# A change to a kernel

A Trainium2 kernel in raw Bass. Each change is traced through the code before it is run; then its result is given, and at the end why.

## The inputs

From the reference program:

~~~python
D_MODEL = 2048
BATCH = 1
SEQ = 256
DEPTH = 1
D_MIX = D_MODEL
HG_DK = 128
HG_DV = 128
HG_WIDTH = D_MIX // 2
HG_HEADS = HG_WIDTH // HG_DV
HG_QK = HG_HEADS * HG_DK
GDN_DK = 128
GDN_DV = 128
GDN_WIDTH = D_MIX - HG_WIDTH
GDN_HEADS = GDN_WIDTH // GDN_DV
GDN_QK = GDN_HEADS * GDN_DK
CONV_K = 4
CHUNK = 64
D_FF = 4 * D_MODEL
N_MOD = 6
EPS = 1e-6
HG_COLS = 2 * HG_QK + 2 * HG_WIDTH
GDN_CONV_CH = 2 * GDN_QK + GDN_WIDTH
GDN_COLS = GDN_CONV_CH + GDN_WIDTH + 2 * GDN_HEADS
IN_COLS = HG_COLS + GDN_COLS
D_CONV = D_MODEL // 2
CONV_WIDTH = 3
N_HEADS = 16
N_KV_HEADS = 4
HEAD_DIM = 64
D_ATTN = N_HEADS * HEAD_DIM
D_KV = N_KV_HEADS * HEAD_DIM
WINDOW = 128
BLOCK = 128
ROPE_THETA = 10000.0
N_BRANCH = 2
D_FF_2 = 5632
SPLIT_SIZES = (D_CONV, D_CONV, D_CONV, D_ATTN, D_KV, D_KV, D_MODEL, D_MODEL)
SPLIT_POINTS = tuple(int(p) for p in np.cumsum(SPLIT_SIZES)[:-1])
D_IN_PROJ = int(sum(SPLIT_SIZES))
_drawn_inputs = setup_inputs
def setup_inputs(seed=0):
    out = dict(first_inputs(seed))
    for name, value in second_inputs(seed + 1).items():
        if name != "x":
            out[name + "_2"] = value
    return out
def setup_inputs(seed=0):
    import zlib
    import numpy as np
    out = dict(_drawn_inputs(seed))
    spreads = {}
    factors = {'post_mix_norm': 2.689,
     'pre_ffn_norm': 2.752,
     'post_ffn_norm': 2.962,
     'hg_norm': 3.445,
     'gdn_norm': 4.327,
     'norm_mix_g_2': 3.163,
     'b_gate_2': 8.0,
     'sink_logits_2': 64.0,
     'norm_ffn_g_2': 15.54,
     'ffn_conv_b_2': 15.13,
     'norm_final_g_2': 7.946}
    for name, (base, spread) in spreads.items():
        noise = np.random.default_rng([zlib.crc32(name.encode()), seed]).standard_normal(out[name].shape)
        drawn = base * np.exp(spread * noise) if base else spread * noise
        out[name] = __import__('jax').numpy.asarray(drawn.astype(out[name].dtype))
    for name, factor in factors.items():
        out[name] = (out[name] * factor).astype(out[name].dtype)
    return out
~~~

## The kernel

This version passes the check below. Parts that the changes do not touch are left out, as marked.

~~~python
from contextlib import ExitStack
import numpy as np
import concourse.bass as bass
from concourse import mybir
F32 = mybir.dt.float32
F32R = mybir.dt.float32r
U32 = mybir.dt.uint32
ALU = mybir.AluOpType
ACT = mybir.ActivationFunctionType
AX = mybir.AxisListType
P = 128
SEQ = 256
NT = SEQ // P
D = 2048
KT = D // P
CH = 512
PK = 2
# ... lines 18 to 23 stand in the diff
EARLY_AT = [(c, 2 * q + j) for q in range(4) for c in range(3) for j in range(2)]
HEADS = 8
GH = 4
GROUPS = HEADS // GH
UN = GH * NT
LEVELS = 7
HALF = P // 2
EPS = 1e-6
LOWEST = -87.0
FF1 = 4 * D
FF2 = 5632
AH, AKV, AD = 16, 4, 64
HG_COLS = 4096
CONV_COLS = 3072
C_ID = 0
C_UP = C_ID + P
# ... lines 40 to 44 left out
ROW_TILES = [
    [("c", KT), ("pre_mix", KT), ("pre_ffn", KT), ("mix2", KT), ("ffn2", KT), ("lb", 2 * HEADS), ("conv_a", 24),
# ... lines 47 to 95 left out
KEPT = {_x[0]: (PAIR_OF[_n], PAIR_OF[:_n + 1].count(PAIR_OF[_n])) for _n, _x in enumerate(CHUNKS)}
def ada_steps():
# ... lines 98 to 104 left out
    assert len(shift) == len(scale) == len(gate) == 2 * KT
# ... lines 106 to 109 left out
GDN_TILES = (["q", "k", "v", "sq", "sk", "grow", "beta", "kk", "qk", "kt", "vt", "p0"]
             + [f"{x}{n}" for n in range(1, LEVELS) for x in ("p", "mod", "xp", "px")
                if (n, x) != (LEVELS - 1, "xp") and (x != "mod" or n == LEVELS - 2)]
# ... lines 113 to 119 left out
TWO_STEPS = sum(_n for _x, _c, _n in SECOND)
TWO_AT, TWO_END, CHUNK_AT = [], {}, {}
for _k, (_x, _c, _n) in enumerate(SECOND):
    TWO_AT += [(_k, _j) for _j in range(_n)]
    TWO_END[len(TWO_AT) - 1] = _k
    CHUNK_AT[(_x, _c)] = _k
# ... lines 126 to 128 left out
TURN_STEP = {_n + 4: SECOND[_k][1] for _n, _k in TWO_END.items() if SECOND[_k][0] == "oo"}
TILE = {}
# ... lines 131 to 139 left out
_number("mod", ["t0", "t1", "t2", "t3"])
_number("gs", ["ab", "abt", "g"])
for _k in range(GROUPS):
    _number(f"gdn{_k}", GDN_TILES)
for _k in range(GROUPS):
    _number(f"hg{_k}", HG_TILES)
# ... lines 146 to 157 left out
def two_blocks(nc, ins, consts, out, probe=None):
    a = ins
    with ExitStack() as ctx:
        def sem(name):
            return ctx.enter_context(nc.semaphore(name))
# ... lines 163 to 170 left out
        early = [at(f"early{n}", [4, CH], 80 + 8 * n if n < 4 else 125 + 8 * n) for n in range(EARLY)]
        early_first = [at(f"early_first{n}", [4, CH], 32 + 8 * (n - 4)) if n >= 4 else early[n] for n in range(EARLY)]
        w_hi = at("w_hi", [RAW, PK, CH], 16, F32R)
        w_lo = at("w_lo", [RAW, PK, CH], 32, F32R)
        op_a = [at("op_a_hi", [KT, SEQ], 48, F32R), at("op_a_lo", [KT, SEQ], 64, F32R)]
        op_b = [[at(f"op_b{n}{x}", [KT // 2, SEQ], 80 + 16 * n + 8 * k, F32R) for k, x in enumerate(("_hi", "_lo"))]
# ... lines 177 to 180 left out
        ones = at("ones", [P], 124.5)
        X = at("X", [NT, D], 125)
        acc = at("acc", [2, D], 141)
# ... lines 184 to 191 left out
        X_T = at("X_T", [KT, SEQ], 173)
# ... lines 193 to 196 left out
        XO = at("XO", [NT, D], 189)
# ... lines 198 to 202 left out
        ab_raw = at("ab_raw", [KT, 16], 194)
        ab_hi = at("ab_hi", [KT, 16], 195, F32R)
        ab_lo = at("ab_lo", [KT, 16], 196, F32R)
# ... lines 206 to 213 left out
        op_c = [at("op_c_hi", [KT, SEQ], 141, F32R), at("op_c_lo", [KT, SEQ], 157, F32R)]
# ... lines 215 to 235 left out
        used = [0]
        def tiny(n):
            used[0] += n
            assert used[0] <= 256
            return small[:, used[0] - n:used[0]]
        c_act, scale_m, shift_m, scale_f, shift_f = (tiny(KT) for _ in range(5))
        lb, one_lb, tmp16 = tiny(HEADS), tiny(HEADS), tiny(KT)
# ... lines 243 to 261 left out
            return bank[:, 2 * n:2 * n + 2, :]
        def side(n):
            if TILE[("mod", 0, "t0")] <= n <= TILE[("gs", 0, "g")]:
                return 0
            return (n + (n >= TILE[("op1", 0, "t0")]) + (n >= TILE[("op3", 0, "t0")])) % 2
        def half(n):
            return bank[:, 6:8, :] if side(n) == 0 else bank[:, 4:6, :]
        def flat(n):
            return half(n).rearrange("p b n -> p (b n)")
        loaded = sem("loaded")
        rows_zeroed = sem("rows_zeroed")
        x_landed = sem("x_landed")
        late = sem("late")
        ab_landed = sem("ab_landed")
        landed = [sem(f"landed{n}") for n in range(RAW)]
        ada_landed = [sem(f"ada_landed{n}") for n in range(2)]
# ... lines 278 to 283 stand in the diff
        taken = [sem(f"pair{n}_taken") for n in range(3)]
        made = sem("made")
        ones_set = sem("ones_set")
        act_step = sem("act_step")
        dve_step = sem("dve_step")
        cols_ready = sem("cols_ready")
        c_floor = sem("c_floor")
        c_exp = sem("c_exp")
        lb_sub = sem("lb_sub")
        lb_exp = sem("lb_exp")
        mod_ready = sem("mod_ready")
        norm_src = sem("norm_src")
        rms_raw = sem("rms_raw")
        xn_ready = sem("xn_ready")
        h32_ready = sem("h32_ready")
        op_hi = sem("op_hi")
# ... lines 300 to 314 left out
                                            "es", "pv")}
        gate = {n: sem("gate_" + n) for n in ("e", "m", "made", "hi", "lo")}
        f2 = {n: sem("f2_" + n) for n in ("made", "cva", "cvg", "e", "h", "hi", "lo", "sum")}
        fin = {n: sem("fin_" + n) for n in ("out", "rest")}
        block = ctx.enter_context(nc.Block())
        class Steps:
            def __init__(self, eng, s):
                self.eng, self.s, self.n = eng, s, 0
            def link(self, ins):
                ins.then_inc(self.s, 1)
                self.n += 1
                self.eng.wait_ge(self.s, self.n)
            def mark(self, ins):
                ins.then_inc(self.s, 1)
                self.n += 1
            def wait(self):
# ... lines 331 to 336 stand in the diff
            raw_landed(act, s, j)
            if isinstance(g, int) and g + gj < RAW:
                pass
            else:
                act.wait_ge(w_used, g + gj - RAW + 1)
            nc.scalar.activation(w_hi[:, gj % RAW], raw[:, j % RAW], ACT.Copy).then_inc(hi_ready, 1)
        def split_lo(dve, g, gj, j):
            dve.wait_ge(hi_ready, g + gj + 1)
            nc.vector.tensor_tensor(w_lo[:, gj % RAW], raw[:, j % RAW], w_hi[:, gj % RAW].bitcast(F32),
                                    ALU.subtract).then_inc(lo_ready, 1)
        def piece(pe, g, gj, hi, lo, kt, where, first, last):
            s = gj % RAW
            pe.wait_ge(hi_ready, g + gj + 1)
            for k in range(PK):
                for t in range(NT):
# ... lines 352 to 355 left out
            for k in range(PK):
                for t in range(NT):
                    mm = nc.tensor.matmul(where[:, t], hi(kt + k, slice(t * P, (t + 1) * P)), w_lo[:, s, k],
                                          start=False, stop=last and k == PK - 1)
            mm.then_inc(w_used, 1)
# ... lines 361 to 369 left out
        def load(sp, s, j, src):
            sp.dma_start(raw[:, j % RAW], src).then_inc(landed[j % RAW], 16)
# ... lines 372 to 380 left out
        KP = KT // PK
# ... lines 382 to 395 left out
        row_src = {
            "c": a["c"][0].rearrange("(r n) -> r n", n=P),
            "pre_mix": a["pre_mix_norm"][0].rearrange("(r n) -> r n", n=P),
            "pre_ffn": a["pre_ffn_norm"][0].rearrange("(r n) -> r n", n=P),
            "mix2": a["norm_mix_g_2"][0].rearrange("(r n) -> r n", n=P),
            "ffn2": a["norm_ffn_g_2"][0].rearrange("(r n) -> r n", n=P),
            "lb": a["hg_lb_logits"].rearrange("a h n -> (a h) n"),
            "conv_a": a["conv_a_w_2"][0].rearrange("k (r n) -> (k r) n", n=P),
            "hg_norm": a["hg_norm"],
            "gdn_norm": a["gdn_norm"],
            "gdn_conv": a["gdn_conv_w"][0].rearrange("k (r n) -> (k r) n", n=P),
            "ffn_conv0": a["ffn_conv_w_2"][0, 0].rearrange("(r n) -> r n", n=P),
            "ffn_conv1": a["ffn_conv_w_2"][0, 1].rearrange("(r n) -> r n", n=P),
            "ffn_conv2": a["ffn_conv_w_2"][0, 2].rearrange("(r n) -> r n", n=P),
            "ffn_bias": a["ffn_conv_b_2"][0].rearrange("(r n) -> r n", n=P),
# ... lines 411 to 417 stand in the diff
            c = ADA_COLS[k // (2 * KT)] + h * 2 * CH
            return w_ada[kt * P:(kt + 1) * P, c:c + 2 * CH]
        def win_piece(n):
            if n < EARLY_STEPS:
                c, k = EARLY_AT[n]
                return w_piece(w_in, PK * k, CHUNKS[c][1])
            if n < GEMM["out"]:
                return w_piece(w_in, PK * (n % KP), CHUNKS[n // KP][1])
            m = n - GEMM["out"]
            return w_piece(w_out, PK * (m % 4) + (KT // 2 if m < 16 else 0), CH * (m // 4 % 4))
        @block.sync
        def _(sp):
            def load_w(name, sn, gn, j, src):
                sp.wait_ge(lo_ready, gn + j - RAW + 1)
                load(sp, sn, j, src)
            sp.dma_start(table[:], consts).then_inc(loaded, 16)
            sp.wait_ge(rows_zeroed, 1)
            for r, tile in enumerate(ROW_TILES):
                k = 0
                for name, n in tile:
                    sp.dma_start(rows[k:k + n, r], row_src[name]).then_inc(loaded, 16)
                    k += n
            sp.dma_start(a_log, bcast(a["gdn_a_log"][0], HEADS)).then_inc(loaded, 16)
            sp.dma_start(dt_b, bcast(a["gdn_dt_bias"][0], HEADS)).then_inc(loaded, 16)
            sp.dma_start(sink, bcast(a["sink_logits_2"][0], AH)).then_inc(loaded, 16)
            sp.dma_start(X[:], x_in).then_inc(x_landed, 16)
            sp.dma_start(ab_raw[:], w_in[:, HG_COLS + 4096:HG_COLS + 4112].rearrange("(k p) n -> p k n", p=P)) \
                .then_inc(ab_landed, 16)
# ... lines 446 to 452 stand in the diff
                sp.dma_start(early_at(n)[:], w_ada[4 * P * r:4 * P * (r + 1), c0:c0 + CH].rearrange("(k p) n -> p k n", p=P)) \
                    .then_inc(early_landed[n % EARLY], 16)
            def load_in(n):
                if n >= RAW:
                    sp.wait_ge(lo_ready, n - RAW + 1)
                load(sp, 0, n, win_piece(n))
            for n in range(32):
                load_early(n)
                for m in EARLY_LOADS.get(n, ()):
                    load_in(m)
            def load_ada(k, dst):
                sp.wait_ge(ada_used, ADA_BASE + k - 1)
                sp.dma_start(dst[:, k % 2], ada_piece(k)).then_inc(ada_landed[k % 2], 16)
            for n in range(EARLY_DONE - RAW, STEPS):
                if n + RAW < STEPS:
# ... lines 468 to 470 left out
                if n == GEMM["out"]:
                    sp.wait_ge(w_used, GEMM["out"])
                    sp.dma_start(X0[:], x_in).then_inc(x_landed, 16)
                if n == HG_FIRST + GROUPS * HG_STAGES + 2:
                    sp.wait_ge(hg["lo"], GROUPS)
                    sp.dma_start(gate_rows[:, 0], bcast(a["b_ada"][0, 2 * D:3 * D], D)).then_inc(late, 16)
                    sp.dma_start(gate_rows[:, 1], bcast(a["post_mix_norm"][0], D)).then_inc(late, 16)
# ... lines 478 to 480 left out
            sp.wait_ge(norm_src, NT)
            sp.dma_start(gate_rows_f[:, 0], bcast(a["b_ada"][0, 5 * D:6 * D], D)).then_inc(late, 16)
            sp.dma_start(gate_rows_f[:, 1], bcast(a["post_ffn_norm"][0], D)).then_inc(late, 16)
            a0 = 3 * 2 * KT
            for k in range(a0, a0 + 2):
                load_ada(k, ada_raw_f)
            def ffn_loads(i):
                si = s - 8 + 16 * i
                for k in range(KP):
                    load_w("ffn", si, si, k, w_piece(w_ff1, PK * k, CH * i))
                    if k in (4, 5):
                        h = k - 4
                        sp.wait_ge(ada_used, ADA_BASE + a0 + 2 * i + h - 1)
                        r = w_ada[i * P:(i + 1) * P, :] if isinstance(i, int) else w_ada[bass.ds(i * P, P), :]
                        sp.dma_start(ada_raw_f[:, h], r[:, 5 * D + 2 * CH * h:5 * D + 2 * CH * (h + 1)]) \
# ... lines 496 to 499 left out
            with sp.Fori(1, FF1 // CH) as i:
# ... lines 501 to 505 left out
            def gate_bias(n):
                b = a["b_gate_2"][0]
                for x in range(2):
                    sp.dma_start(gbias[n % 2][:, x], bcast(b[D * x + CH * n:D * x + CH * (n + 1)], CH)).then_inc(late, 16)
            for n in range(TWO_STEPS):
                load_w("two", g, g, n, two_piece(n))
                if n == CONV_STEP - 2:
                    sp.wait_ge(att["lo"], 2)
                    gate_bias(0)
                    gate_bias(1)
                for m in (2, 3):
                    if n == 8 * CHUNK_AT[("zb", 1)] + 8 + 24 * (m - 2) + 6:
                        sp.wait_ge(taken[CHUNK_AT[("zb", m - 2)] % 2], two_uses(CHUNK_AT[("zb", m - 2)]) + 1)
# ... lines 519 to 523 left out
            with sp.Fori(1, FF2 // CH) as i:
# ... lines 525 to 531 left out
            sp.dma_start(fin_norm[:], bcast(a["norm_final_g_2"], D)).then_inc(late, 16)
# ... lines 533 to 535 left out
            for h in range(2):
                for t, s in ((0, fin["out"]), (1, fin["rest"])):
                    part = slice(D // 2 * h, D // 2 * (h + 1))
                    sp.wait_ge(s, h + 1)
                    sp.dma_start(o_out[:, t, part], XO[:, t, part]).then_inc(stored, 16)
            sp.wait_ge(stored, 16 * 2 * NT)
        @block.tensor
        def _(pe):
            reader = [None, None]
            def tile_free(n):
                if reader[side(n)] is not None:
                    pe.wait_ge(*reader[side(n)])
            def tile_done(mm, n, s, value):
                mm.then_inc(made, 1)
                reader[side(n)] = (s, value)
            def units(n, fn, s, value, count=UN):
                tile_free(n)
                for u in range(count):
                    mm = fn(u, flat(n)[:, u * P:(u + 1) * P])
                tile_done(mm, n, s, value)
            def turned(o, src):
                return nc.tensor.transpose(o, src, ident)
            def mul(o, l, r):
                return nc.tensor.matmul(o, l, r, start=True, stop=True)
            pe.wait_ge(loaded, N_LOADED)
            n = TILE[("rows", 0, "rows")]
            units(n, lambda u, o: turned(o, rows[:, u]), cols_ready, 1, 7)
            def column_sums(n, src, done):
                tile_free(n)
# ... lines 565 to 577 stand in the diff
                n = TILE[("op0", 0, f"t{q}")]
# ... lines 579 to 584 stand in the diff
                units(n, lambda u, o: turned(o, XN[:, u % NT, (4 * q + u // NT) * P:(4 * q + u // NT + 1) * P]),
                      h32_ready, 4 + q + 1)
            def turn_rows(k, q):
                n = TILE[(f"op{k}", 0, f"t{q}")]
                units(n, lambda u, o: turned(o, X[:, u % NT, (4 * q + u // NT) * P:(4 * q + u // NT + 1) * P]),
                      op_lo, 4 * k + q + 1)
            def first_chunk(g, where, k):
                if k == 3:
                    pe.wait_ge(op_lo, 15)
                for j in range(KP):
                    if k == 1 and j == 1:
                        turn_normed(3)
                    if k == 3 and j == 2:
                        pe.wait_ge(taken[SECOND_LAST % 2], two_uses(SECOND_LAST) + 1)
                        turn_rows(3, 3)
                    pe.wait_ge(op_lo, 4 * k + j // 2 + 1)
# ... lines 601 to 603 left out
            QF, KF, VF, E, GM, MT, QK, CT, X_, XT, PP, VB, KG, QD = gd_t
# ... lines 605 to 609 left out
            def decay_stages():
# ... lines 611 to 614 left out
                tile_free(n)
                for kt in range(KT):
# ... lines 617 to 619 left out
                    mm = nc.tensor.matmul(o, ab_lo[:, kt], op_a[0][:, kt], start=False, stop=kt == KT - 1)
                tile_done(mm, n, gd["abt"], 1)
# ... lines 622 to 624 left out
                tile_free(n)
                for t in range(NT):
                    mm = nc.tensor.transpose(flat(n)[:, t * 16:(t + 1) * 16], abt[0:16, t * P:(t + 1) * P], ident[0:16, 0:16])
                tile_done(mm, n, gd["ab"], 1)
# ... lines 629 to 634 left out
                tile_free(n)
                for t in range(NT):
                    mm = mul(flat(n)[:, t * HEADS:(t + 1) * HEADS], upper, log_a[:, t])
                tile_done(mm, n, gd["g"], 1)
                yield
                yield
            def gdn_stages(g):
# ... lines 642 to 651 left out
                def square_sums(x):
                    W("sq", x + 1, 2)
                    n, src = T(("sq", "sk")[x]), [CT, X_][x]
                    tile_free(n)
                    for b in range(2):
                        mm = mul(half(n)[:, b], ones[:], src[:, 4 * b:4 * b + 4].rearrange("p u n -> p (u n)"))
                    tile_done(mm, n, gd["lnp"], 2 * g + x + 1)
# ... lines 659 to 674 left out
                units(T("kk"), lambda u, o: mul(o, KF[:, u], QD[:, u]), gd["kk"], g + 1)
                units(T("qk"), lambda u, o: mul(o, KF[:, u], QF[:, u]), gd["qk"], g + 1)
# ... lines 677 to 685 left out
                for lev in range(1, LEVELS - 1):
# ... lines 687 to 689 left out
                    units(T(f"p{lev}"), lambda u, o: mul(o, ct[:, u], X_[:, u]), gd["p"], (LEVELS - 1) * g + lev)
                    if lev == LEVELS - 2:
                        pe.wait_ge(ada_used, ADA_BASE + 2 * KT * (g + 1))
# ... lines 693 to 695 left out
                    units(T(f"xp{lev}"), lambda u, o: mul(o, XT[:, u], PP[:, u]), gd["xx"], (LEVELS - 2) * g + lev)
                    units(T(f"px{lev}"), lambda u, o: mul(o, PP[:, u], XT[:, u]), gd["x"], LEVELS * g + lev + 1)
# ... lines 698 to 701 left out
                units(T(f"p{lev}"), lambda u, o: mul(o[HALF:, :HALF], CT[:HALF, u, HALF:], X_[:HALF, u, :HALF]),
# ... lines 703 to 705 left out
                units(T(f"px{lev}"), lambda u, o: mul(o[:HALF, HALF:], PP[HALF:, u, :HALF], XT[HALF:, u, HALF:]),
# ... lines 707 to 710 left out
                units(T("u"), lambda u, o: mul(o, XT[:, u], VB[:, u]), gd["u"], g + 1)
                W("kg")
                units(T("wt"), lambda j, o: mul(o, KG[:, j], XT[:, NT * j + 1]), gd["wt"], g + 1, GH)
                yield
                W("u")
                units(T("s1"), lambda j, o: mul(o, KG[:, GH + j], PP[:, NT * j]), gd["s1"], g + 1, GH)
# ... lines 717 to 719 left out
                units(T("ws"), lambda j, o: mul(o, E[:, j], E[:, GH + j]), gd["vn"], g + 1, GH)
# ... lines 721 to 724 left out
                def gd_out(u, o):
                    j, t = u // NT, u % NT
                    mm = nc.tensor.matmul(o, QK[:, u], PP[:, u], start=True, stop=t == 0)
                    if t == 1:
                        mm = nc.tensor.matmul(o, QD[:, j], E[:, GH + j], start=False, stop=True)
                    return mm
# ... lines 731 to 736 left out
            def hg_stages(g):
# ... lines 738 to 744 left out
                for lev in range(LEVELS):
                    pe.wait_ge(hg["qe"], LEVELS * g + lev + 1)
                    pe.wait_ge(hg["ke"], LEVELS * g + lev + 1)
                    if lev < LEVELS - 1:
                        units(T(f"lev{lev}"), lambda u, o: mul(o, KE[lev % 2][:, u], QE[lev % 2][:, u]),
                              hg["pred"], (LEVELS + 1) * g + lev + 1)
                    else:
                        units(T(f"lev{lev}"), lambda u, o: mul(o[:HALF, HALF:], KE0[:, u, :HALF], QE0[:, u, HALF:]),
                              hg["pred"], (LEVELS + 1) * g + lev + 1)
                    yield
                units(T("diag"), lambda u, o: mul(o, K[:, u], Q[:, u]), hg["pred"], (LEVELS + 1) * (g + 1))
# ... lines 756 to 762 left out
                units(T("s1"), lambda j, o: mul(o, KE0[:, GH + j], i_in(NT * j)), hg["s1"], g + 1, GH)
# ... lines 764 to 767 left out
                def hg_out(u, o):
                    j, t = u // NT, u % NT
                    mm = nc.tensor.matmul(o, A[:, u], i_in(u), start=True, stop=t == 0)
                    if t == 1:
                        mm = nc.tensor.matmul(o, QE0[:, j], QE0[:, GH + j], start=False, stop=True)
                    return mm
# ... lines 774 to 779 left out
            def gate_sums(name, q, src, ada, done, halves=(0, 1)):
                pe.wait_ge(ada_used, ada)
                for h in halves:
                    n = TILE[(name, 0, q + str(h))]
                    tile_free(n)
                    for b in range(2):
                        mm = mul(half(n)[:, b], ones[:], src[:, (2 * h + b) * CH:(2 * h + b + 1) * CH])
                    tile_done(mm, n, gt_ready, done + h)
            def stages():
                for _ in range(FIRST - 9):
                    yield
                yield from decay_stages()
                yield
                yield
                for g in range(GROUPS):
                    yield from gdn_stages(g)
                for g in range(GROUPS):
                    yield from hg_stages(g)
                for _ in range(GT_STEP - HG_FIRST - GROUPS * HG_STAGES):
                    yield
                gate_sums("gt", "m", acc_w, ADA_BASE + 6 * KT, 1)
            stage = stages()
            hi, lo = of(op_a)
            for n in range(STEPS):
                if n < EARLY_STEPS:
# ... lines 805 to 814 stand in the diff
                    c, k = n // KP, n % KP
                    if k == 0:
                        pe.wait_ge(taken[c % 2], PAIR_OF[:c].count(c % 2))
                    piece(pe, 0, n, hi, lo, PK * k, pair(c % 2), k == 0, k == KP - 1)
                else:
                    c, k = (n - GEMM["out"]) // 4, n % 4
                    if k == 0:
                        pe.wait_ge(taken[c % 2], USES["out"][c % 2] + c // 2)
                    if k == 0 and c % 4 == 0:
                        s = gd if c < 4 else hg
                        pe.wait_ge(s["hi"], GROUPS)
                        pe.wait_ge(s["lo"], GROUPS)
                    piece(pe, 0, n, *of_b(8 if c < 4 else 0), PK * k, pair(c % 2), k == 0, k == 3)
                next(stage, None)
            next(stage, None)
            for q in range(3):
                turn_normed(q)
            u_ff = USES["ffn"]
            def turn_block(src, s):
                for kt in range(4):
                    for t in range(NT):
                        mm = turned(flat(0)[:, kt * SEQ + t * P:kt * SEQ + (t + 1) * P], src[:, t, kt * P:(kt + 1) * P])
                mm.then_inc(s, 1)
            def up(i, g):
                pe.wait_ge(taken[2], u_ff[2] + i - 1)
                chunk(pe, g, 0, of(op_a), KT, pair(2))
# ... lines 841 to 869 left out
            gate_sums("gt2", "f", acc_f, ADA_BASE + 8 * KT, 3, (0,))
            down(FF1 // CH - 1, g0 + 248, 0, begin=lambda: gate_sums("gt2", "f", acc_f, ADA_BASE + 8 * KT, 3, (1,)))
# ... lines 872 to 875 left out
            def attention_stages():
# ... lines 877 to 887 left out
                for b in range(8):
                    kv, t = b // 2, b % 2
                    n = TILE[("att", 0, f"sc{b}")]
                    tile_free(n)
                    for par in range(2):
                        part = slice(AD * par, AD * par + AD)
                        for x in range(2):
                            pr = 2 * kv + x
                            mm = mul(half(n)[:, par, x * SEQ:(x + 1) * SEQ], QTs[pr // 4][part, NT * (pr % 4) + t],
                                     KTs[part, NT * kv:NT * kv + NT].rearrange("p t n -> p (t n)"))
                    tile_done(mm, n, att["s"], b + 1)
# ... lines 899 to 905 left out
                    tile_free(n)
                    for u in range(4):
                        for kb in range(2):
                            v = proj2[:, kb, 8 * CH + 256 + kv * AD:8 * CH + 256 + (kv + 1) * AD]
                            mm = nc.tensor.matmul(flat(n)[:, u * AD:(u + 1) * AD], PT[b % 2][:, 2 * u + kb], v,
                                                  start=kb == 0, stop=kb == 1)
                    tile_done(mm, n, att["pv"], b + 1)
# ... lines 913 to 972 left out
            def up2(i, g, turn=None):
# ... lines 974 to 976 left out
                else:
                    chunk(pe, g, 0, of(op_a), KT, pair(2))
# ... lines 979 to 1017 left out
        def _(act):
# ... lines 1019 to 1037 left out
            def rms(src, junk, *waits):
# ... lines 1039 to 1042 left out
                st.link(f(r_a, sq_sum, ACT.Ln, scale=1.0 / D, bias=eps))
# ... lines 1044 to 1054 left out
            def squares(src, c, into):
                part = slice(CH * c, CH * (c + 1))
                if squared[0]:
                    act.wait_ge(sq_part, squared[0])
                st.link(f(into[:, 0:CH], src[:, 0, part], ACT.Square, accum_out=parts[:, 0, c:c + 1]))
                f(into[:, 0:CH], src[:, 1, part], ACT.Square, sq_part, accum_out=parts[:, 1, c:c + 1])
                squared[0] += 1
            def root(n):
                act.wait_ge(sq_ready, n)
                st.link(f(r_a, sq_sum, ACT.Ln, scale=1.0 / D, bias=eps))
# ... lines 1065 to 1076 left out
            for q in range(4):
                n = TILE[("op0", 0, f"t{q}")]
                take(n)
                f(X_T[:, 4 * q:4 * q + 4].rearrange("p k n -> p (k n)"), flat(n), ACT.Copy, xt_ready)
# ... lines 1081 to 1084 left out
            def finish_heads(s, g, T, squares, sq, dst):
# ... lines 1086 to 1089 left out
                st.link(f(hrstd, hsum, ACT.Ln, scale=1.0 / P, bias=eps))
# ... lines 1091 to 1098 left out
            QF, KF, VF, E, GM, MT, QK, CT, X_, XT, PP, VB, KG, QD = gd_t
# ... lines 1100 to 1102 left out
            def decay_stages():
# ... lines 1104 to 1116 left out
                f(gs_t2, gs_t2, ACT.Ln, gd["lz"], bias=ones[:, 0:1])
# ... lines 1118 to 1123 left out
            def gdn_stages(g):
# ... lines 1125 to 1142 left out
                def inverse_norm(x, name, e):
                    take(T(name))
                    f(tile(e), flat(T(name)), ACT.Ln, gd["lnp"], bias=eps)
# ... lines 1146 to 1299 left out
            st.link(f(r_a, sq_sum, ACT.Ln, scale=1.0 / D, bias=eps))
# ... lines 1301 to 1348 left out
            def attention_stages():
# ... lines 1350 to 1359 left out
                for b in range(8):
                    yield
                    act.wait_ge(att["mx"], b + 1)
                    for x in range(4):
                        sc = S[b % 2][:, 2 * x:2 * x + 2].rearrange("p u n -> p (u n)")
                        ins = f(sc, sc, ACT.Exp, bias=k_nm[:, 4 * (b % 2) + x:4 * (b % 2) + x + 1],
# ... lines 1366 to 1482 left out
            for h in range(2):
                part = XO[:, 1, D // 2 * h:D // 2 * (h + 1)]
                f(part, part, ACT.Copy, fin["rest"], scale=r_n[:, 1:2])
        @block.vector
        def _(dve):
# ... lines 1488 to 1495 left out
            def tt(out_, x, y, op, s=None):
                ins = v.tensor_tensor(out_, x, y, op)
                return ins if s is None else ins.then_inc(s, 1)
            def sigmoid_tail(t):
                st.link(v.tensor_scalar(t, t, 1.0, None, ALU.add))
                st.link(v.reciprocal(t, t))
            v.memset(eps, EPS)
            v.memset(ones[:], 1.0).then_inc(ones_set, 1)
# ... lines 1504 to 1511 left out
            st.link(tt(c_act, col("c"), tmp16, ALU.mult))
            dve.wait_ge(lb_exp, 2)
            st.link(tt(one_lb, lb, one_lb, ALU.add))
            st.link(v.reciprocal(one_lb, one_lb))
            st.link(tt(lb, lb, one_lb, ALU.mult))
            st.link(v.tensor_scalar(one_lb, lb, -1.0, 1.0, ALU.mult, ALU.add))
            def add_ada(kt, src, dst, first=False):
                if first:
                    v.tensor_scalar(dst, src, kt, None, ALU.mult).then_inc(ada_used, 1)
                else:
                    v.scalar_tensor_tensor(out=dst, in0=src, scalar=kt, in1=dst, op0=ALU.mult, op1=ALU.add).then_inc(ada_used, 1)
            def add_woven_ada(k):
                kt, h = k % (2 * KT) // 2, k % 2
                dve.wait_ge(ada_landed[h], 16 * (k // 2) + 16)
                if kt:
                    dve.wait_ge(ada_used, ADA_BASE + k - 1)
                add_ada(c_act[:, kt:kt + 1], ada_raw[:, h], acc_w[:, 2 * CH * h:2 * CH * (h + 1)], kt == 0)
            def newton(k, r=None, done=None):
                if not k:
                    dve.wait_ge(rms_raw, 1)
                st.link(v.tensor_scalar(r_ms, sq_sum, 1.0 / D, EPS, ALU.mult, ALU.add))
# ... lines 1533 to 1535 left out
                st.link(v.tensor_scalar(r_b, r_b, -0.5, 1.5, ALU.mult, ALU.add))
# ... lines 1537 to 1541 left out
            def gather(n):
                dve.wait_ge(sq_part, 4 * n)
                v.tensor_reduce(sq_sum, parts, AX.X, ALU.add).then_inc(sq_ready, 1)
# ... lines 1545 to 1559 left out
            def operand(name, k, r, scale, shift):
                dve.wait_ge(rms_raw, r + 1)
                newton(r)
                def normed(q):
                    part = slice(CH * q, CH * (q + 1))
                    for t in range(NT):
                        ins = v.tensor_scalar(XN[:, t, part], X[:, t, part], r_n[:, t:t + 1], None, ALU.mult)
                    ins.then_inc(xn_ready, 1)
                def modulated(q):
# ... lines 1569 to 1572 left out
                    for kt in range(4):
                        x = 4 * q + kt
                        src = flat(n)[:, kt * SEQ:(kt + 1) * SEQ]
                        ins = v.tensor_scalar(H32[:, q % 2, kt], src, scale[:, x:x + 1], shift[:, x:x + 1],
                                              ALU.mult, ALU.add)
# ... lines 1578 to 1586 left out
                modulated(2)
                for j in (4, 5):
                    split_lo(dve, GEMM["ffn"], j, j)
                low_rows(k, 2, H32[:, 0])
                modulated(3)
                for j in (6, 7):
                    split_lo(dve, GEMM["ffn"], j, j)
                low_rows(k, 3, H32[:, 1])
            bias = col("b_ada")
            def add_shift(n, c0, shift, b0, s):
                tt(shift, flat(n)[:, c0:c0 + KT], bias[:, b0:b0 + KT], ALU.add, s)
            def add_scale(n, c0, scale, b0, gain, done):
                tt(scale, flat(n)[:, c0:c0 + KT], bias[:, b0:b0 + KT], ALU.add, mod_ready)
                dve.wait_ge(mod_ready, done)
                st.link(v.scalar_tensor_tensor(out=scale, in0=scale, scalar=1.0, in1=gain, op0=ALU.add, op1=ALU.mult))
            def add_early(n):
# ... lines 1603 to 1621 stand in the diff
                dve.wait_ge(xt_ready, q + 1)
                for kt in range(4 * q, 4 * q + 4):
                    ins = v.tensor_scalar(X_T[:, kt], X_T[:, kt], scale_m[:, kt:kt + 1], shift_m[:, kt:kt + 1],
                                          ALU.mult, ALU.add)
                ins.then_inc(h32_ready, 1)
            def early_low(q):
                low_rows(0, q, X_T[:, 4 * q:4 * q + 4])
            def early_split(*pieces):
                for n in pieces:
                    split_lo(dve, 0, n, n)
            newton(0)
            scaled_rows()
            for n in range(4):
                add_early(n)
            early_split(0, 1, 2, 3)
            early_operand(0)
            add_early(4)
            early_low(0)
            add_early(5)
            early_split(4, 5)
            add_early(6)
            early_split(6)
            add_early(7)
            early_split(7)
            add_early(8)
            early_operand(1)
            add_early(9)
            early_low(1)
            early_split(8, 9)
            add_early(10)
            early_split(10, 11)
            add_early(11)
# ... lines 1654 to 1667 left out
            def finish_heads(name, s, g, T, squares, sq, res, dst):
                dve.wait_ge(s[sq], g + 1)
                v.tensor_reduce(hsum, squares[:], AX.X, ALU.add).then_inc(s["ss"], 1)
# ... lines 1671 to 1686 left out
            QF, KF, VF, E, GM, MT, QK, CT, X_, XT, PP, VB, KG, QD = gd_t
            def blocks(t, lev):
                return tile(t).rearrange("p (b n) -> p b n", n=2 << lev)
            def hg_stages(g):
# ... lines 1691 to 1699 left out
                for j in range(GH):
                    h = g * GH + j
                    ins = v.tensor_scalar(D1[:, NT * j:NT * j + NT], D0[:, NT * j:NT * j + NT], one_lb[:, h:h + 1],
                                          lb[:, h:h + 1], ALU.mult, ALU.add)
                ins.then_inc(hg["f"], 1)
                dve.wait_ge(hg["f"], g + 1)
                st.link(v.tensor_scalar(K[:], D1[:], -1.0, 1.0, ALU.mult, ALU.add))
                yield
                dve.wait_ge(hg["lf"], g + 1)
                for u in range(UN):
                    ins = v.tensor_tensor_scan(B[:, u], ones[:], D0[:, u], 0.0, ALU.mult, ALU.add)
# ... lines 1711 to 1766 left out
            def decay_stages():
# ... lines 1768 to 1774 left out
                st.link(tt(gs_t1, ab[:, :, 0:HEADS], dt_b.unsqueeze(1).to_broadcast(per_head), ALU.add))
# ... lines 1776 to 1782 left out
                st.link(v.scalar_tensor_tensor(out=gs_t1, in0=gs_t1, scalar=0.0, in1=gs_t2, op0=ALU.max, op1=ALU.add))
# ... lines 1784 to 1793 left out
            def add_modulation(g):
                n = TILE[(f"gdn{g}", 0, "mod5")]
                take(n)
                if g == 0:
                    add_shift(n, 0, shift_f, 3 * KT, mod_ready)
                else:
                    add_scale(n, 0, scale_f, 4 * KT, col("pre_ffn"), 6)
            def gdn_stages(g):
# ... lines 1802 to 1815 left out
                for x, (name, c) in enumerate((("q", QF), ("k", KF), ("v", VF))):
                    W("tap", x + 1, 3)
                    src, dst = flat(T(name)).rearrange("p (j n) -> p j n", j=GH), tile(c).rearrange("p (j n) -> p j n", j=GH)
                    for tap in (2, 1, 0):
                        back = 3 - tap
                        for j in range(GH):
                            w = taps[:, 24 * tap + HEADS * x + g * GH + j:24 * tap + HEADS * x + g * GH + j + 1]
                            ins = v.scalar_tensor_tensor(out=dst[:, j, back:], in0=src[:, j, :SEQ - back], scalar=w,
                                                         in1=dst[:, j, back:], op0=ALU.mult, op1=ALU.add)
# ... lines 1825 to 1906 left out
            def gate_row(name, q, dst, rows_, landed_late):
                dve.wait_ge(late, landed_late)
                for h in range(2):
                    n = TILE[(name, 0, q + str(h))]
                    take(n)
                    part = slice(1024 * h, 1024 * (h + 1))
                    tt(dst[:, part], flat(n), rows_[:, 0, part], ALU.add, gt_ready)
                    dve.wait_ge(gt_ready, (1 if q == "m" else 3) + h)
                    st.link(tt(dst[:, part], dst[:, part], rows_[:, 1, part], ALU.mult))
                    yield
            def times_gate(src, c, gate_):
                d = src[:, :, CH * c:CH * (c + 1)]
                st.mark(tt(d, d, gate_[:, CH * c:CH * (c + 1)].unsqueeze(1).to_broadcast([P, NT, CH]), ALU.mult))
# ... lines 1920 to 1932 left out
            def add_out(c):
# ... lines 1934 to 1936 left out
                tt(d, d, pair(c % 2), ALU.add, taken[c % 2])
# ... lines 1938 to 1956 left out
            for t in range(NT):
                v.scalar_tensor_tensor(out=X[:, t], in0=Y1[:, t], scalar=r_n[:, t:t + 1], in1=X0[:, t],
                                       op0=ALU.mult, op1=ALU.add).then_inc(norm_src, 1)
# ... lines 1960 to 1967 left out
            def add_down(dst, i, c, g):
                x = (c + 1) % 2
                dve.wait_ge(w_used, g)
                tt(dst[:, :, CH * c:CH * (c + 1)], dst[:, :, CH * c:CH * (c + 1)], pair(x), ALU.add, taken[x])
# ... lines 1972 to 1977 left out
            def add_ffn_ada(kt, h, first=False):
                a0 = 6 * KT
                dve.wait_ge(ada_landed[h], 16 * (a0 // 2 + kt) + 16)
                if not first:
                    dve.wait_ge(ada_used, ADA_BASE + a0 + 2 * kt + h - 1)
                add_ada(c_act[:, kt:kt + 1] if isinstance(kt, int) else c_act[:, bass.ds(kt, 1)], ada_raw_f[:, h],
# ... lines 1984 to 2016 left out
            def residual_quarter(q):
                part = slice(CH * q, CH * (q + 1))
                for t in range(NT):
                    ins = v.scalar_tensor_tensor(out=X[:, t, part], in0=Y[:, t, part], scalar=r_n[:, t:t + 1], in1=X[:, t, part],
                                                 op0=ALU.mult, op1=ALU.add)
# ... lines 2022 to 2037 left out
            def rotate(t, src, heads, outs, s=None):
# ... lines 2039 to 2050 left out
                for o in outs:
                    ins = tt(o[:, :, 32:64], t1, t2, ALU.add)
# ... lines 2053 to 2056 left out
            def soft(b):
# ... lines 2058 to 2062 left out
                v.scalar_tensor_tensor(out=sc, in0=flat(n).rearrange("p (u n) -> p u n", n=SEQ), scalar=AD ** -0.5, in1=mask,
                                       op0=ALU.mult, op1=ALU.add).then_inc(att["s"], 1)
# ... lines 2065 to 2073 left out
            def weigh(b):
                kv, t, o = b // 2, b % 2, 4 * (b % 2)
                dve.wait_ge(att["es"], b + 1)
                st.link(tt(k_rd[:, o:o + 4], k_sum[:, o:o + 4], k_es[:, o:o + 4], ALU.add))
# ... lines 2078 to 2085 left out
            def attention_stages():
# ... lines 2087 to 2108 left out
                for x in range(2):
                    dve.wait_ge(att["hi"], 1 + x)
                    part = [op_b[1][y][:, 4 * x:4 * x + 4].rearrange("p k n -> p (k n)") for y in range(2)]
                    tt(part[1], flat(TILE[("att", 0, f"at{x}")]), part[0].bitcast(F32), ALU.subtract, att["lo"])
                    yield
            def conv_stages():
                taps_a = col("conv_a")
                for g in range(2):
# ... lines 2117 to 2124 left out
                    for j in range(4):
                        ins = v.scalar_tensor_tensor(out=dst[:, j, 1:], in0=src[:, j, :SEQ - 1], scalar=w(0, j), in1=dst[:, j, 1:],
                                                     op0=ALU.mult, op1=ALU.add)
                    st.link(ins)
                    for j in range(4):
                        ins = v.scalar_tensor_tensor(out=dst[:, j, :SEQ - 1], in0=src[:, j, 1:], scalar=w(2, j),
                                                     in1=dst[:, j, :SEQ - 1], op0=ALU.mult, op1=ALU.add)
# ... lines 2132 to 2139 left out
                    part = [op_b[0][x][:, 4 * g:4 * g + 4].rearrange("p k n -> p (k n)") for x in range(2)]
                    tt(part[1], tile(M), part[0].bitcast(F32), ALU.subtract, att["lo"])
# ... lines 2142 to 2149 left out
            def gate_in(k, x, n):
# ... lines 2151 to 2154 left out
                for t in range(NT):
                    ins = v.scalar_tensor_tensor(out=z_t[n % 2][y][:, t], in0=pair(k % 2)[:, t], scalar=r_two[:, t:t + 1],
                                                 in1=gbias[n % 2][:, y], op0=ALU.mult, op1=ALU.add)
# ... lines 2158 to 2168 left out
            def add_mix(k, n):
                d = X[:, :, CH * n:CH * (n + 1)]
                tt(d, d, pair(k % 2), ALU.add, taken[k % 2])
# ... lines 2172 to 2206 left out
            def conv_up(i, k, dst, s):
# ... lines 2208 to 2212 left out
                for j in range(4):
                    ins = v.tensor_scalar(dst[:, j], src[:, j], at_(taps_f[1], j), at_(bias_f, j), ALU.mult, ALU.add)
                ins.then_inc(f2["sum"], 1)
                dve.wait_ge(f2["sum"], 4 * i + 2 * k + 1)
                for j in range(4):
                    ins = v.scalar_tensor_tensor(out=dst[:, j, 1:], in0=src[:, j, :SEQ - 1], scalar=at_(taps_f[0], j),
                                                 in1=dst[:, j, 1:], op0=ALU.mult, op1=ALU.add)
                ins.then_inc(f2["sum"], 1)
                dve.wait_ge(f2["sum"], 4 * i + 2 * k + 2)
                for j in range(4):
                    ins = v.scalar_tensor_tensor(out=dst[:, j, :SEQ - 1], in0=src[:, j, 1:], scalar=at_(taps_f[2], j),
                                                 in1=dst[:, j, :SEQ - 1], op0=ALU.mult, op1=ALU.add)
# ... lines 2225 to 2247 left out
            def times_final(c):
                part = slice(CH * c, CH * (c + 1))
                dve.wait_ge(taken[(c + 1) % 2], _u[(c + 1) % 2] - 1 + c // 2)
                st.mark(tt(XO[:, :, part], X[:, :, part], fin_norm[:, part].unsqueeze(1).to_broadcast([P, NT, CH]), ALU.mult))
# ... lines 2252 to 2267 left out
            for h in range(2):
                part = XO[:, 0, D // 2 * h:D // 2 * (h + 1)]
                v.tensor_scalar(part, part, r_n[:, 0:1], None, ALU.mult).then_inc(fin["out"], 1)
        @block.gpsimd
        def _(pool):
# ... lines 2273 to 2282 left out
            for n in range(4):
                k = CHUNK_AT[("oo", n)]
                pool.wait_ge(taken[k % 2], two_uses(k) + 1)
                p.tensor_tensor(ma[:, 0], ma[:, 0], ma[:, 1], ALU.add).then_inc(gate["m"], 1)
# ... lines 2287 to 2305 left out
~~~

## The check

Each version is built for the chip and then run in the instruction-level simulator with its race detector on. The run must end, and the outputs must be finite and agree with the reference within bounds. A version can fail by a data race, a semaphore race, a deadlock, NaN or inf, wrong values, a read of memory that it has not written, or a refusal by the build. The simulator fills memory that was never written with NaN and refuses most reads of bytes that still belong to an earlier tile. The race detector takes semaphore waits and drains, with what follows from them, as order. Queue order serves between TensorE's matmuls and transposes, except in the row-tile case below; on another engine it does not order a compute instruction's write after an earlier compute instruction's read, whatever the distance. It also counts as data races, when nothing orders them, two engines on one PSUM bank and 32-partition quadrant, reads included; two matmuls from different row tiles of one tiling mode into one bank and quadrant; and two Pool instructions in which different Q7 cores both read or both write the same 16 partitions, the cores being counted from each operand's start partition. A wait on an engine's compute instruction covers its earlier compute instructions. Most reads of SBUF or PSUM bytes last written under another tensor's name are refused, padding included.

## Change 1, to the kernel above

~~~diff
--- before.py
+++ after.py
@@ -18,6 +18,8 @@
 RAW = 4
 EARLY = 6
 EARLY_STEPS = 24
+EARLY_PE = [(3,), (2, 3)]
+EARLY_DVE = [[_k for _k in range(4) if _k not in _x] for _x in EARLY_PE]
 EARLY_LOADS = {7: range(0, 4), 11: range(4, 8), 17: (8, 9), 19: (10, 11), 21: (12, 13), 25: (14, 15), 27: (16, 17), 29: (18, 19)}
 EARLY_DONE = 20
 EARLY_SPLITS = [range(0, 4), range(4, 9), range(9, 15), range(15, EARLY_DONE + 1)]
@@ -278,6 +280,7 @@
         early_landed = [sem(f"early_landed{n}") for n in range(EARLY)]
         xt_ready = sem("xt_ready")
         ada_used = sem("ada_used")
+        early_used = sem("early_used")
         hi_ready = sem("hi_ready")
         lo_ready = sem("lo_ready")
         w_used = sem("w_used")
@@ -331,6 +334,8 @@
                 self.eng.wait_ge(self.s, self.n)
         def raw_landed(eng, s, j):
             eng.wait_ge(landed[j % RAW], 4 * (s + j - j % RAW) + 16)
+        def early_sums_done(pairs):
+            return 2 * sum(len(EARLY_DVE[p % 2]) for p in range(pairs))
         def early_at(n):
             return early[n % EARLY] if n >= EARLY else early_first[n]
         def split_hi(act, s, j, g, gj):
@@ -411,7 +416,7 @@
             "b_ada": a["b_ada"][0].rearrange("(r n) -> r n", n=P),
         }
         N_LOADED = 16 * (1 + len(row_src) + 3)
-        ADA_BASE = 8 * KT
+        ADA_BASE = 2 * 2 * sum(len(x) for x in EARLY_DVE) * 4
         ADA_COLS = [3 * D, 4 * D, 2 * D, 5 * D]
         def ada_piece(k):
             kt, h = k % (2 * KT) // 2, k % 2
@@ -446,7 +451,8 @@
             def load_early(n):
                 q, r, x = n // 8, n % 8 // 2, n % 2
                 if n >= EARLY:
-                    sp.wait_ge(ada_used, 4 * (n - EARLY + 2 - n % 2))
+                    sp.wait_ge(ada_used, early_sums_done((n - EARLY) // 2 + 1))
+                    sp.wait_ge(early_used, (n - EARLY) // 2 + 1)
                 c0 = D * x + CH * q
                 if n == EARLY + 4:
                     sp.wait_ge(xt_ready, 4)
@@ -565,13 +571,31 @@
                 for j in range(KT):
                     mm = mul(flat(n)[:, j:j + 1], src[:, j * P:(j + 1) * P], ones[:, 0:1])
                 tile_done(mm, n, mod_ready, done)
+            def early_column(q, x, j):
+                n = TILE[("mod", 0, f"t{q}")]
+                c = CH * (q % 2) + 4 * x + j
+                return flat(n)[:, c:c + 1]
+            def early_turn(q, r):
+                if r == 0:
+                    pe.wait_ge(*((mod_ready, q - 1) if q >= 2 else (xt_ready, 4)))
+                m = 4 * q + r
+                for x in range(2):
+                    pe.wait_ge(early_landed[(2 * m + x) % EARLY], 16 * ((2 * m + x) // EARLY) + 16)
+                for x in range(2):
+                    src = early_at(2 * m + x)
+                    for k in EARLY_PE[m % 2]:
+                        kt = 4 * r + k
+                        for j in range(4):
+                            mm = nc.tensor.matmul(early_column(q, x, j), src[:, k, j * P:(j + 1) * P], c_act[:, kt:kt + 1],
+                                                  start=r == 0 and k == EARLY_PE[0][0] and x == 0 and j == 0, stop=False)
+                mm.then_inc(early_used, 1)
             def early_sums(q):
-                pe.wait_ge(ada_used, 32 * (q + 1))
+                pe.wait_ge(ada_used, early_sums_done(4 * (q + 1)))
                 n = TILE[("mod", 0, f"t{q}")]
-                tile_free(n)
                 for x in range(2):
                     for j in range(4):
-                        mm = mul(flat(n)[:, 4 * x + j:4 * x + j + 1], acc[:, x, (4 * q + j) * P:(4 * q + j + 1) * P], ones[:, 0:1])
+                        mm = nc.tensor.matmul(early_column(q, x, j), acc[:, x, (4 * q + j) * P:(4 * q + j + 1) * P], ones[:, 0:1],
+                                              start=False, stop=x == 1 and j == 3)
                 tile_done(mm, n, mod_ready, q + 1)
             pe.wait_ge(xn_ready, 2)
             for q in range(4):
@@ -579,6 +603,8 @@
                 units(n, lambda u, o: turned(o, XN[:, u % NT, (4 * q + u // NT) * P:(4 * q + u // NT + 1) * P]),
                       xt_ready, q + 1)
             pe.wait_ge(ones_set, 1)
+            for r in range(4):
+                early_turn(0, r)
             def turn_normed(q):
                 pe.wait_ge(xn_ready, 3 + q)
                 n = TILE[("op1", 0, f"t{q}")]
@@ -805,10 +831,14 @@
                     c, k = EARLY_AT[n]
                     if n % 6 == 0:
                         early_sums(n // 6)
+                        if n < 18:
+                            early_turn(n // 6 + 1, 0)
                         pe.wait_ge(op_lo, n // 6 + 1)
                     if n == 4:
                         pe.wait_ge(xt_ready, 4)
                     piece(pe, 0, n, hi, lo, PK * k, pair(c), k == 0, k == KP - 1)
+                    if n % 6 >= 3 and n < 18:
+                        early_turn(n // 6 + 1, n % 6 - 2)
                     if n == EARLY_STEPS - 1:
                         reader[1] = (taken[2], 1)
                 elif n < GEMM["out"]:
@@ -1603,19 +1633,22 @@
                 q, r = n // 4, n % 4
                 for x in range(2):
                     dve.wait_ge(early_landed[(2 * n + x) % EARLY], 16 * ((2 * n + x) // EARLY) + 16)
-                for k in range(4):
+                used = early_sums_done(n)
+                for k in EARLY_DVE[n % 2]:
                     kt = 4 * r + k
                     for x in range(2):
                         dst, src = acc[:, x, CH * q:CH * (q + 1)], early_at(2 * n + x)[:, k]
                         if kt:
-                            dve.wait_ge(ada_used, 8 * n + 2 * k + x - 1)
+                            dve.wait_ge(ada_used, used - 1)
                         add_ada(c_act[:, kt:kt + 1], src, dst, kt == 0)
+                        used += 1
             def early_operand(q):
                 n = TILE[("mod", 0, f"t{q}")]
                 take(n)
                 part = slice(4 * q, 4 * q + 4)
-                st.mark(tt(shift_m[:, part], flat(n)[:, 0:4], bias[:, part], ALU.add))
-                tt(scale_m[:, part], flat(n)[:, 4:8], bias[:, KT + 4 * q:KT + 4 * q + 4], ALU.add, mod_ready)
+                c = CH * (q % 2)
+                st.mark(tt(shift_m[:, part], flat(n)[:, c:c + 4], bias[:, part], ALU.add))
+                tt(scale_m[:, part], flat(n)[:, c + 4:c + 8], bias[:, KT + 4 * q:KT + 4 * q + 4], ALU.add, mod_ready)
                 dve.wait_ge(mod_ready, q + 1)
                 st.link(v.scalar_tensor_tensor(out=scale_m[:, part], in0=scale_m[:, part], scalar=1.0,
                                                in1=col("pre_mix")[:, part], op0=ALU.add, op1=ALU.mult))
~~~

### Trace

1. Hunks in order.
 - Constants: `EARLY_PE = [(3,), (2, 3)]`, so `EARLY_DVE = [[0,1,2],[0,1]]`.
 - New semaphore `early_used`.
 - `early_sums_done(pairs)` counts the DVE adds.
 - `ADA_BASE` becomes 2·2·5·4 = 80, previously 128.
 - `load_early` waits on both `ada_used` and `early_used`.
 - PE: `early_column` and `early_turn` are new. `early_sums` now accumulates on top of the turns in bank 6 or 7 and drops `tile_free`.
 - PE: four turns run for q = 0 before the loop. Later turns are woven between pieces.
 - DVE: `add_early` skips the PE's k values, and `early_operand` reads at column `CH * (q % 2)`.

2. Do the counts close? Pair n gives 2·3 = 6 adds when even and 4 when odd, so 16 pairs give 80, which equals `ADA_BASE`. `early_sums(q)` waits 20(q+1): 20, 40, 60, 80. In `add_early`, `used` starts at `early_sums_done(n)`. For n=1 that is 6, so the first add waits for 5, which is the previous add into the same x half two adds back. The running increment keeps that distance through n=15, whose last add has used=79 and waits for 78. Only n%4 == 0 with k=0 has kt=0, and k=0 stays on the DVE, so `first` still initialises each quarter of `acc`.

3. Coverage of products: even m gives k=3 to the PE, odd m gives 2 and 3. The DVE has the complement. Each (kt, x, j) product is added exactly once.

4. PSUM. The `mod` tiles lie on side 0, `bank[:, 6:8]`. Quarter q uses flat columns 512·(q%2)+0..7, so q=0 and 2 use bank 6 and q=1 and 3 use bank 7. The start flag is set only at r=0, k=3, x=0, j=0, which clears that one bank's bits over all four quadrants. The other seven columns overwrite on first contact and accumulate later, as the Trainium skill's PSUM page describes for `first_mm`. `early_sums` uses start=False over the same eight columns. No lost sum arises.

5. Is the bank free when a turn starts? q=0 and q=1 wait `xt_ready` 4, ACT's last read of the op0 tiles. q=2 waits `mod_ready` 1 and q=3 waits `mod_ready` 2, each the increment of the `early_operand` reading the same bank. While the DVE reads bank 6 for q=0, the PE writes bank 7. The shift read is marked earlier on the DVE and is covered by the later `mod_ready` increment. Closed.

6. Operands. `c_act` is written by `st.link(tt(c_act, ...))` on the DVE before `newton(0)` and `scaled_rows()`. The PE's `xn_ready` 2 wait precedes its turns; the body of `scaled_rows` is left out, but its position after the link orders `c_act` if it feeds that semaphore. All operands are fp32 SBUF with K=128, M=128, N=1: legal.

7. Slot reuse through SP. Load n overwrites load n-6, pair (n-6)//2, loads 10 and 11 apart, since loads 4 and 5 do not use the normal slots. It waits for that pair's DVE adds and for `early_used ≥ (n-6)//2+1`. First case, n=6: adds 6, `early_used` 1. Middle, n=18: pair 6, needs 7. Last, n=31: pair 12, needs 13. The PE performs m in order 0..15: four before the loop, then m=4 at n=0, m=5..7 after pieces 3..5, and so on. One increment follows each m's last matmul. These DMA overwrites are ordered.

8. Deadlock question: m=5 sits behind piece 3. Piece 3 needs loads issued after `load_early(7)`, needing `early_used` 1. m=5 needs loads 10 and 11, needing 3. `add_early(8)` needs loads 16 and 17, `early_used` 6, given by m=5. `add_early(10)` needs 8, given by m=7 behind piece 5, whose split comes earlier. `add_early(11)` needs 9, given by m=8 just after `early_sums(1)`. No cycle in the printed part.

9. Loads 4 and 5 do not use the normal slots. `early_first[n]` for n ≥ 4 is `at(..., [4, CH], 32 + 8 * (n - 4))`: load 4 occupies 32..40 KiB and load 5 occupies 40..48 KiB. `w_lo = at("w_lo", [RAW, PK, CH], 32, F32R)` is 4·4 KiB, also 32..48. The alias was formerly read only by the DVE. Now `early_turn(0, 2)` (m=2) reads k=3 of both: 38..40 and 46..48 KiB. These lie in `w_lo[:, 1]` (36..40) and `w_lo[:, 3]` (44..48).

10. Who writes there, and after what? The DVE runs `add_early` 0..3, then `early_split(0, 1, 2, 3)`, before `early_operand(0)`. `split_lo` waits only `hi_ready ≥ gj + 1`. Is that ordered behind m=2's turn?
 - `split_hi` waits `raw_landed`; for gj < 4 it takes the `pass` branch, so no `w_used`.
 - Raw pieces 0..3 are issued at `EARLY_LOADS` key 7, after `load_early(7)`, which waits `early_used ≥ 1`: only m=0 is covered.
 - `add_early(3)` waits for landings of loads 6 and 7, again behind `early_used ≥ 1`.
 - The first wait requiring `early_used ≥ 3` is in `load_early(10)`, issued after raw pieces 0..3 and first needed by `add_early(5)`, after the splits.

11. Could another PE signal close it? `made` for `early_sums(0)` comes after the turns, but the DVE takes it in `early_operand(0)`, after the splits. ACT's copies of the op0 tiles use `made` increments issued before the turns. Some ACT lines around its first splits are left out, but no ACT hunk exists, and `early_used` is waited on only in SP's `load_early`. `xt_ready` 4 also precedes the turns. So the DVE writes of `w_lo[:, 1]` and `w_lo[:, 3]` have no order after the PE reads of `early_first[4]` and `early_first[5]`.

12. Other aliases: m=0, 1 and 3 use slots at 80..112, refilled only by guarded DMAs in the printed lines. Later use of 80..112 by `op_b` follows the early sums. `early[4]` and `early[5]` at 157..173 alias `op_c`, used much later.

13. Weighing. The arithmetic, PSUM flags, bank split and counts hold. The fault is a write-after-read between the DVE and the PE on 38..40 and 46..48 KiB. The PE likely finishes first in time, so values would probably be right, but between these two engines the detector accepts only semaphore waits and drains, with what follows from them, as order. A data race is forecast.

Verdict before the run: it fails with a data race (chance of passing: 7 in 100).

### Result

The version failed with a data race.

~~~text
RaceCondition: Single-core race (core 0)
WRITE(w_lo_59) without proper synchronization with prior op READ(early_first4_56) which is PE instruction #64, but this WRITE is only synchronized with PE instructions through #47.
Prior Instruction I-1743 :  PE Matmult wait:S[early_landed5]>=16 out=[dt.float32@bank_set+3072:[[4096, 128], [1, 1]]] in=[dt.float32@small_68_set+11:[[256, 128], [1, 1]], dt.float32@early_first4_56_set+1536:[[2048, 128], [1, 128]]] start_tensor_calc=False stop_tensor_calc=False tile_size=(128, 128) tile_position=(0, 0) 
Current Instruction I-12970 : DVE TensorTensor wait:S[hi_ready]>=2 out=[dt.float32r@w_lo_59_set+1024:[[4096, 128], [1, 1024]]] in=[dt.float32@raw_49_set+1024:[[4096, 128], [1, 1024]], dt.float32@w_hi_58_set+1024:[[4096, 128], [1, 1024]]] op=AluOpType.subtract  update:S[lo_ready]++1
~~~

## Trying a fix

Steps 9 to 11 already found this fault. The DVE subtract behind `hi_ready` 2 writes `w_lo[:, 1]` (offset 1024), and PE matmul #64 reads k=3 of `early_first4` (offset 1536), while the DVE knows the PE only through #47. The DVE needs `early_used` 3 before piece 1.

~~~diff
--- before.py
+++ after.py
@@ -1667,4 +1667,5 @@
             for n in range(4):
                 add_early(n)
+            dve.wait_ge(early_used, 3)
             early_split(0, 1, 2, 3)
             early_operand(0)
~~~

The third `early_used` increment follows the last matmul of m=2, so both aliased slots are read before pieces 1 and 3 write `w_lo`. Turns 0 to 2 need only loads 0 to 5, `c_act` and `xt_ready` 4, none of which needs these splits, so no deadlock is seen. The remaining risk is a left-out tensor that shares bytes with the last early slots and whose writer does not wait for their PE reads. Chance of passing: 81 in 100.

The patched version passed the check.

The pass confirms that `early_used` 3 orders both aliased slots, and that the risk of a left-out tensor, a guess at left-out lines, brought no failure; nothing was run on a chip. The patch cures the fault and keeps the change. It gives up overlap of piece 0's split with these turns. "need only loads 0 to 5, `c_act` and `xt_ready` 4" leaves out earlier waits in the PE's queue, such as `pe.wait_ge(ones_set, 1)`, without harm.

## Why change 1 failed

Before the change only VectorE's own adds, which its semaphore waits follow, consumed these buffers. The rule, that a write needs an order after another engine's read, by semaphore waits or drains and what follows from them, comes from the message and the check. The Trainium skill's overview calls unsynchronised concurrent access to the same memory a real hazard. On a chip nothing holds the write back, but whether it overtakes the read depends on timing (not run).

The trace in hindsight. The trace's forecast was right, by the real cause. Steps 9 to 11 decided it: the overlap, then the search for a wait that reaches the first splits. The first message names the slot 1 pair; slot 3 follows from the same printed lines but is not named. Recounted: 80 adds, thresholds 20 to 80, the load waits 1, 7 and 13, and the byte ranges all hold. Step 6 leaned on the unprinted body of `scaled_rows`, and step 11 on unprinted ACT lines; the failing run settles the second for slot 1, and the patched version's pass supports the first, the absence of a deadlock and the PSUM accumulation in the simulator.

To carry over. When a second engine begins to read a buffer whose bytes are later reused under another name, check every later writer of those bytes, not only the DMA refill, for an order, direct or through other waits, after the new reader's last read of those bytes.
